# A change to a kernel

A Trainium2 kernel in raw Bass. Each change is traced through the code before it is run; then its result is given, and at the end why.

## The inputs

From the reference program:

~~~python
D_MODEL = 1024
BATCH = 1
SEQ = 1024
DEPTH = 2
CTX_LEN = 256
GRID_W = 64
D_MIX = D_MODEL
N_GROUPS = 4
GROUP_W = D_MIX // N_GROUPS
HEAD_DIM = 64
GROUP_HEADS = GROUP_W // HEAD_DIM
NORM_EPS = 1e-6
CONV_W = GROUP_W
MLA_HEADS = GROUP_HEADS
MLA_NOPE = HEAD_DIM
MLA_ROPE = HEAD_DIM // 2
MLA_QK = MLA_NOPE + MLA_ROPE
MLA_V = HEAD_DIM
MLA_W = MLA_HEADS * MLA_V
KV_RANK = D_MODEL // 8
ROPE_BASE = 10000.0
Q_BLOCK = 128
RWKV_HEADS = GROUP_HEADS
RWKV_N = HEAD_DIM
RWKV_W = GROUP_W
DECAY_LORA = 64
ICLR_LORA = 64
GATE_LORA = 128
RWKV_GN_EPS = 64e-5
RET_HEADS = GROUP_HEADS
RET_DK = HEAD_DIM
RET_DV = HEAD_DIM
RET_W = GROUP_W
RET_CHUNK = 128
RET_THETA_BASE = 10000.0
N_EXP = 16
CAP_FACTOR = 2
EXP_FF = D_MODEL
COLS_CONV = 3 * CONV_W
COLS_MLA = MLA_HEADS * MLA_QK + KV_RANK + MLA_ROPE
COLS_RWKV = 3 * RWKV_W + DECAY_LORA + ICLR_LORA + GATE_LORA
COLS_RET = 4 * RET_W
IN_COLS = COLS_CONV + COLS_MLA + COLS_RWKV + COLS_RET
~~~

The reference program's inputs, by name, type and shape:

~~~text
x: float32 [1, 1024, 1024]
c: float32 [1, 1024]
ctx: float32 [1, 256, 1024]
c_ctx: float32 [1024]
w_ada: float32 [2, 1024, 6144]
b_ada: float32 [2, 6144]
g_norm1: float32 [2, 1024]
g_norm2: float32 [2, 1024]
w_in: float32 [2, 1024, 3360]
w_out: float32 [2, 1024, 1024]
conv_w: float32 [2, 3, 256]
g_out_conv: float32 [2, 256]
g_kv_norm: float32 [2, 128]
w_uk: float32 [2, 128, 256]
w_uv: float32 [2, 128, 256]
g_q_norm: float32 [2, 96]
g_k_norm: float32 [2, 96]
g_out_mla: float32 [2, 256]
rwkv_mu: float32 [2, 1024]
rwkv_w0: float32 [2, 2, 256]
rwkv_w2: float32 [2, 2, 64, 256]
rwkv_a0: float32 [2, 2, 256]
rwkv_a2: float32 [2, 2, 64, 256]
rwkv_g2: float32 [2, 128, 256]
rwkv_k_k: float32 [2, 256]
rwkv_k_a: float32 [2, 256]
rwkv_r_k: float32 [2, 256]
g_ln_x: float32 [2, 256]
g_ret_norm: float32 [2, 256]
w_router: float32 [2, 1024, 16]
b_router: float32 [2, 16]
w_gate: float32 [2, 16, 1024, 1024]
w_up: float32 [2, 16, 1024, 1024]
w_down: float32 [2, 16, 1024, 1024]
~~~

## The kernel

This version passes the check below. Parts that the changes do not touch are left out, as marked.

~~~python
from contextlib import ExitStack
import numpy as np
import concourse.bass as bass
from concourse import mybir
ALU = mybir.AluOpType
ACT = mybir.ActivationFunctionType
F32 = mybir.dt.float32
I32 = mybir.dt.int32
U32 = mybir.dt.uint32
AX_X = mybir.AxisListType.X
P = 128
D = 1024
KT = D // P
CTX, SEQ = 256, 1024
T = CTX + SEQ
NT = T // P
NCT = CTX // P
DEPTH = 2
GRID_W = 64
EPS = 1e-6
GW = 256
HD = 64
H = 4
QK = 96
C_MLA, C_RWKV, C_RET = 768, 1312, 2336
W_MLA, W_RET = 544, 1024
NE, FF = 16, 1024
CAPX, CAPC = 2 * SEQ // NE, 2 * CTX // NE
CH = 64
# ... lines 30 to 40 left out
    def up(self, n=1):
        self.made += n
        return self.sem, n
    def at(self, k):
        return self.sem, self.base + k
# ... lines 46 to 48 left out
        self.ctx, self.nc, self.by, self.free, self.n = ctx, nc, {}, [], 0
# ... lines 50 to 74 left out
    after, from_ = i[:, None] % CH > j[None, :], i[:, None] % CH >= j[None, :]
# ... lines 76 to 132 left out
def col(v, n):
    return v.rearrange("(k p) -> p k", k=n)
# ... lines 135 to 137 left out
MOD_OUT = [(1, 0), (1, 2 * D), (1, 4 * D)]
MOD_LOADS = KT
class ModRows:
    def __init__(self, nc, g, I, sb, blocks, bank, ring):
        self.nc, self.g, self.I, self.blocks, self.bank, self.ring = nc, g, I, blocks, bank, ring
        self.n = MOD_LOADS * len(blocks)
        self.w = sb("mod_w", [P, ring, 4, 512])
        self.bias = sb("mod_b", [P, len(blocks), 512])
        self.rows = self.bias
        sg = g.sg
        self.w_in, self.b_in = [sg(f"mod_in{i}") for i in range(ring)], sg("mod_bias_in")
# ... lines 149 to 154 left out
    def load(self, sp, j):
# ... lines 156 to 159 left out
        sp.dma_start(self.w[:, j % self.ring].rearrange("p q n -> p (q n)"), self.I["w_ada"][l, k * P:(k + 1) * P, c0:c0 + 2 * D]) \
            .then_inc(*self.w_in[j % self.ring].up(16))
    def product(self, pe, j):
        b, k = divmod(j, MOD_LOADS)
        pe.wait_ge(*self.w_in[j % self.ring].at(16 * (j // self.ring + 1)))
# ... lines 165 to 170 left out
    def add_bias(self, dve, b):
# ... lines 172 to 174 left out
        self.nc.vector.tensor_tensor(self.rows[:, b], self.g.ps[:, self.bank, :], self.bias[:, b], ALU.add).then_inc(*self.used.up())
    def store(self, sp, b):
        l, c0 = self.blocks[b]
        sp.wait_ge(*self.used.at(b + 1))
        for q in range(4):
            sp.dma_start(self.g.mod[l, :, c0 + 512 * q:c0 + 512 * q + 512], self.rows[32 * q:32 * q + 2, b]).then_inc(*self.stored.up(16))
def first_weights(g):
    return g.yT[:, 4:8].rearrange("p a n -> p (a n)")[:, 0:KT * 512].rearrange("p (k n) -> p k n", k=KT)
def stage_norm1(nc, g, I, l):
    sg, ps, hT = g.sg, g.ps, g.hT
    with ExitStack() as cx:
        sb = Bufs(nc, cx, f"n{l}")
        xb = sb("xb", [P, 3, D])
        xn = sb("xn", [P, 2, D])
# ... lines 189 to 191 left out
        mc = sb("mc", [P, 2, 2, KT])
        gn = sb("gn", [P, KT])
        G = sb("G", [P, 2, KT])
# ... lines 195 to 202 left out
        x_in, small, sq, normed = [sg(f"w_slot{i}") for i in range(3)], sg("small_in"), sg("sq_done"), sg("normed")
        tr, ev_a, ev_d, coef, chain = sg("transposed"), sg("evac_a"), sg("evac_d"), sg("coef"), sg("dve_chain")
        with nc.Block() as block:
            @block.sync
            def _(sp):
                with nc.allow_non_contiguous_dma(reason="vectors into columns"):
                    if first:
                        sp.dma_start(cc[:, :, 0], col(I["c"][0], KT)).then_inc(*small.up(16))
                        sp.dma_start(cc[:, :, 1], col(I["c_ctx"], KT)).then_inc(*small.up(16))
                    else:
                        for s in range(2):
                            for w in range(2):
                                sp.dma_start(mc[:, s, w], col(g.mod[l, s, w * D:(w + 1) * D], KT)).then_inc(*small.up(16))
                    sp.dma_start(gn[:], col(I["g_norm1"][l], KT)).then_inc(*small.up(16))
                def weights(j):
                    if j >= RW:
                        sp.wait_ge(*mm.at(j - RW + 1))
                    sp.dma_start(wa[:, j % RW].rearrange("p k q n -> p k (q n)"),
                                 I["w_ada"][l].rearrange("(k p) f -> p k f", p=P)[:, 2 * j:2 * j + 2, 0:2 * D]).then_inc(*wa_in[j % RW].up(16))
                for t in range(NT):
                    if t >= 3:
                        sp.wait_ge(*normed.at(t - 2))
                    sp.dma_start(xb[:, t % 3], g.x_rows(I, l, t)).then_inc(*x_in[t % 3].up(16))
# ... lines 226 to 232 left out
                sp.dma_start(mla_weights(g), I["w_in"][l].rearrange("(k p) f -> p k f", p=P)[:, :, C_MLA:C_MLA + W_MLA]).then_inc(*pw_in.up(16))
                sp.wait_ge(*pw_in.at(16))
            n_coef = 3 if first else 2
            def evac_act(act, t):
                act.wait_ge(*tr.at(2 * t + 1))
                if first:
                    nc.scalar.copy(hT[:, 0:4, t * P:(t + 1) * P], ps[:, 2 * (t % 2), :].rearrange("p (k n) -> p k n", k=4)).then_inc(*ev_a.up())
# ... lines 240 to 248 left out
            def _(act):
# ... lines 250 to 253 left out
                for t in range(NT):
                    act.wait_ge(*x_in[t % 3].at(16 * (t // 3 + 1)))
                    if t >= 1:
                        act.wait_ge(*sq.at(t))
                    nc.scalar.activation(junk[:], xb[:, t % 3], ACT.Square, accum_out=ss[:, t:t + 1]).then_inc(*sq.up())
# ... lines 259 to 279 left out
            def _(dve):
                link = linker(dve, chain)
                def coefficients():
# ... lines 283 to 292 left out
                    for s in range(2):
                        nc.vector.scalar_tensor_tensor(G[:, s], mc[:, s, 1], 1.0, gn[:], ALU.add, ALU.mult).then_inc(*coef.up())
# ... lines 295 to 299 left out
                for t in range(NT):
                    dve.wait_ge(*sq.at(t + 1))
                    nc.vector.tensor_scalar(rs[:, t:t + 1], ss[:, t:t + 1], 1.0 / D, EPS, ALU.mult, ALU.add).then_inc(*g.vr.up())
# ... lines 303 to 305 left out
                    nc.vector.tensor_scalar(xn[:, t % 2], xb[:, t % 3], rs[:, t:t + 1], None, ALU.mult).then_inc(*normed.up())
# ... lines 307 to 316 left out
            def _(pool):
                for t in range(NT):
                    pool.wait_ge(*g.vr.at(t + 1))
                    nc.gpsimd.tensor_tensor(rs[:, t:t + 1], rs[:, t:t + 1], g.mhalf[:, 0:1], ALU.pow).then_inc(*g.rq.up())
            @block.tensor
            def _(pe):
# ... lines 323 to 331 left out
                for t in range(NT):
                    pe.wait_ge(*normed.at(t + 1))
                    for half in range(2):
                        if t >= 2:
                            pe.wait_ge(*(ev_d if half else ev_a).at(t - 1))
# ... lines 337 to 351 left out
def stage_project(nc, g, I, l, M, need_ctx):
    sg, ps, hT, yT = g.sg, g.ps, g.hT, g.yT
# ... lines 354 to 356 left out
    NG, RW = len(groups), 2
# ... lines 358 to 385 left out
    with ExitStack() as cx:
        sb = Bufs(nc, cx, f"p{l}")
# ... lines 388 to 396 left out
        w_in = [sg(f"w_slot{i}") for i in range(RW)]
# ... lines 398 to 410 left out
        def w_ready(eng, n):
            eng.wait_ge(*w_in[n % RW].at(16 * (n // RW + (1 if n % RW else 0))))
# ... lines 413 to 420 left out
        with nc.Block() as block:
            @block.sync
            def _(sp):
                for n, (c0, wd, kind, o) in enumerate(groups):
# ... lines 425 to 428 left out
                    if n:
                        sp.dma_start(w[n % RW][:, :, 0:wd], I["w_in"][l].rearrange("(k p) f -> p k f", p=P)[:, :, c0:c0 + wd]) \
                            .then_inc(*w_in[n % RW].up(16))
                    if n == 1:
                        with nc.allow_non_contiguous_dma(reason="vectors into columns"):
                            sp.dma_start(mu[:], col(I["rwkv_mu"][l], 8)).then_inc(*small.up(16))
                            for i in range(3):
                                sp.dma_start(cw[:, i], col(I["conv_w"][l, i], 2)).then_inc(*small.up(16))
                            sp.dma_start(go[:], col(I["g_out_conv"][l], 2)).then_inc(*small.up(16))
                            sp.dma_start(gm[:], col(I["g_out_mla"][l], 2)).then_inc(*small.up(16))
            @block.tensor
            def _(pe):
# ... lines 441 to 459 left out
                def product(n, j, b, x, y, first, last):
                    cols = slice(j * P, (j + 1) * P)
# ... lines 462 to 517 left out
            def _(act):
# ... lines 519 to 549 left out
                for what, n, x in items:
# ... lines 551 to 556 left out
                    if u == tok_u[0] - 1:
                        nc.scalar.activation(M[:, 6:8, y0:T], yT[:, 2:4, y0:T], ACT.Square).then_inc(*sqd.up())
                    if q == 2:
                        for i in range(2):
                            act.wait_ge(*prod.at(i + 1))
                            nc.scalar.activation(M[:, 4 + i], M[:, 2 + i], ACT.Square).then_inc(*sqd.up())
                    if q == 5:
# ... lines 564 to 568 left out
                        nc.scalar.activation(M[:, 6, y0:T], M[:, 6, y0:T], ACT.Exp, scale=-0.5).then_inc(*g.rq.up())
# ... lines 570 to 574 left out
            def _(dve):
                link = linker(dve, chain)
                def hidden_sum(i):
                    if i in (S2, S4):
                        dve.wait_ge(*sd.at(i - 1))
                    a, b, op = {S1: (token_half(hT, 0, 1), token_half(hT, 1, 1), ALU.add),
                                S2: (hsum(S1), token_half(hT, 0, 0), ALU.subtract),
                                S3: (token_half(hT, 0, 0), token_half(hT, 0, 1), ALU.subtract),
                                S4: (token_half(hT, 1, 0), hsum(S2), ALU.subtract)}[i]
# ... lines 584 to 641 left out
                def variance(r, spans, n):
                    for s in spans:
                        t0, tw = SPANS[s]
                        dve.wait_ge(*csum.at(n + s))
                        ins = nc.vector.tensor_scalar(M[:, r, t0:t0 + tw], ps[:, 6 + s % 2, 0:tw], 1.0 / GW, EPS, ALU.mult, ALU.add)
# ... lines 647 to 709 left out
            def _(pool):
                if not need_ctx:
                    nc.gpsimd.memset(M[:, 0:6, 0:CTX], 0.0).then_inc(*pad.up())
                for what, n, x in items:
# ... lines 714 to 722 left out
                    for r, c in ((1, C21), (0, C12)):
                        pool.wait_ge(*joined_at(u_of[n, x], c))
                        t = NCT + 4 * r + x
# ... lines 726 to 729 left out
def mla_weights(g):
    return g.yT[:, 4:8].rearrange("p a n -> p (a n)")[:, 0:KT * W_MLA].rearrange("p (k n) -> p k n", k=KT)
def stage_project_mla(nc, g, I, l, S, need_ctx):
    sg, ps, hT = g.sg, g.ps, g.hT
    QT, KTr, V = S["QT"], S["KT"], S["V"]
    w = mla_weights(g)
    HALF = W_MLA // 2
    LAT = slice(384, 512)
    with ExitStack() as cx:
        sb = Bufs(nc, cx, f"m{l}")
        ZB = 4
        z = sb("z", [P, ZB, W_MLA])
# ... lines 742 to 751 left out
        sq = sb("sq", [P, 2, 8, QK])
        s8 = sb("s8", [P, 2, 8])
        ra = sb("ra", [P, 8, 32])
        rb = sb("rb", [P, 8, 32])
        small, tabs_in, chain = sg("small_in"), sg("mla_tabs"), sg("dve_chain")
        zm, ze = [sg("mm_done"), sg("pm_first")], [sg("pm_rows"), sg("pm_first_rows")]
# ... lines 758 to 763 stand in the diff
            return need_ctx or t >= NCT
        def heads_of(t):
            return slice(0 if has_q(t) else 4, 8)
        def n_queries(t):
            return sum(has_q(u) for u in range(t))
        def n_latent(t):
            return 2 * t if t else 1
        def n_head(k):
            return min(k + 2, NT) + k + 1
# ... lines 773 to 778 stand in the diff
                sp.dma_start(wkv[:, GW:2 * GW], I["w_uv"][l]).then_inc(*small.up(16))
                sp.wait_ge(*ones.at(1))
                for i, name in enumerate(("g_q_norm", "g_k_norm")):
                    sp.dma_start(grow[:, i], row(I[name][l])[:, 64:96]).then_inc(*tabs_in.up(16))
# ... lines 783 to 788 stand in the diff
                        mod.load(sp, j)
                    for b in range(len(MOD_PREP)):
                        mod.store(sp, b)
                    sp.wait_ge(*mod.stored.at(64 * len(MOD_PREP)))
            @block.scalar
            def _(act):
                def rows_out(t, a):
                    act.wait_ge(*zm[1 - a].at(t + 1 if a else n_queries(t + 1)))
                    lo = 0 if a == 0 else HALF if has_q(t) else LAT.start
                    hi = HALF if a == 0 else W_MLA
                    nc.scalar.copy(z[:, t % ZB, lo:hi], ps[:, ZBANK[a], 0:hi - lo]).then_inc(*ze[1 - a].up())
                def latent_squares(t):
# ... lines 801 to 803 left out
                    nc.scalar.activation(junk[:], z[:, t % ZB, LAT], ACT.Square, accum_out=st[:, t, 0:1]).then_inc(*sqd.up())
                def latent_out(t):
# ... lines 806 to 810 left out
                    nc.scalar.activation(cT[:, t % 2], ps[:, 0, 0:P], ACT.Copy, scale=gkv[:, 0:1]).then_inc(*cte.up())
                def row_squares(t):
# ... lines 813 to 815 left out
                    if has_q(t):
                        act.wait_ge(*ze[1].at(n_queries(t + 1)))
                        nc.scalar.activation(q[:, 0:4, 0:64], zz[:, 0:256].rearrange("p (h d) -> p h d", h=4), ACT.Square)
                        nc.scalar.activation(q[:, 0:4, 64:96], zz[:, 256:384].rearrange("p (h d) -> p h d", h=4), ACT.Square)
                    nc.scalar.activation(q[:, 4:8, 64:96], zz[:, 512:544].unsqueeze(1).broadcast_to([P, 4, 32]), ACT.Square)
                def keys_values(t):
# ... lines 822 to 824 left out
                    nc.scalar.activation(sq[:, t % 2, 4:8, 0:64], ps[:, b, 0:256].rearrange("p (h d) -> p h d", h=4), ACT.Square) \
                        .then_inc(*hsq.up())
                def put_out(t):
                    if t == 0:
                        act.wait_ge(*tabs_in.at(80))
                    for i, dst in enumerate((QT, KTr)):
                        if i == 1 or has_q(t):
# ... lines 832 to 843 stand in the diff
                        put_out(j - 3)
                    if j < NT:
                        if has_q(j):
                            rows_out(j, 0)
# ... lines 848 to 853 stand in the diff
                def latent_variance(t):
                    dve.wait_ge(*sqd.at(t + 1))
                    nc.vector.tensor_scalar(st[:, t, 1:2], st[:, t, 0:1], 1.0 / P, EPS, ALU.mult, ALU.add).then_inc(*g.vr.up())
                def latent(t):
                    dve.wait_ge(*g.rq.at(n_latent(t)))
                    dve.wait_ge(*ze[0].at(t + 1))
                    if t >= 2:
                        dve.wait_ge(*ctd.at(t - 1))
                    nc.vector.tensor_scalar(cn[:, t % 2], z[:, t % ZB, LAT], st[:, t, 1:2], None, ALU.mult).then_inc(*cnd.up())
                def head_variance(t):
# ... lines 864 to 866 left out
                    nc.vector.tensor_scalar(s, s, 1.0 / QK, EPS, ALU.mult, ALU.add).then_inc(*g.vr.up())
                def normed(t):
# ... lines 869 to 874 left out
                    if has_q(t):
                        dve.wait_ge(*ze[1].at(n_queries(t + 1)))
# ... lines 877 to 881 left out
                def rotated(t):
# ... lines 883 to 888 left out
                    for i in range(0 if has_q(t) else 1, 2):
                        ins = nc.vector.tensor_tensor(q[:, 4 * i:4 * i + 4, 64:96], q[:, 4 * i:4 * i + 4, 64:96],
                                                      grow[:, i].unsqueeze(1).broadcast_to([P, 4, 32]), ALU.mult)
                        if i == 0 or t >= NCT:
                            link(ins)
                    if t >= NCT:
                        r = rope[:, t - NCT]
                        nc.vector.tensor_tensor(ra[:], q[:, :, 64:96], r[:, 0].unsqueeze(1).broadcast_to([P, 8, 32]), ALU.mult)
                        q5 = q[:, :, 64:96].rearrange("p h (a s f) -> p h a s f", a=2, s=2)
                        b5 = rb[:].rearrange("p h (a s f) -> p h a s f", a=2, s=2)
                        r5 = r[:, 1].rearrange("p (a s f) -> p a s f", a=2, s=2)
                        for s in range(2):
                            ins = nc.vector.tensor_tensor(b5[:, :, :, s], q5[:, :, :, 1 - s],
                                                          r5[:, :, s].unsqueeze(1).broadcast_to([P, 8, 2, 8]), ALU.mult)
# ... lines 903 to 909 stand in the diff
                    if j >= 2:
# ... lines 911 to 923 stand in the diff
                        nc.gpsimd.tensor_tensor(st[:, j, 1:2], st[:, j, 1:2], g.mhalf[:, 0:1], ALU.pow).then_inc(*g.rq.up())
                    if j >= 1:
# ... lines 926 to 931 stand in the diff
                    if a:
                        if t >= 1:
# ... lines 934 to 939 stand in the diff
                        ins = nc.tensor.matmul(ps[:, ZBANK[a], 0:hi - lo], hT[:, k, t * P:(t + 1) * P], w[:, k, lo:hi],
                                               start=(k == 0), stop=(k == KT - 1))
                    ins.then_inc(*zm[1 - a].up())
                def latent_turned(t):
                    pe.wait_ge(*cnd.at(t + 1))
                    if t >= 1:
                        pe.wait_ge(*cte.at(t))
                    nc.tensor.transpose(ps[:, 0, 0:P], cn[:, t % 2], g.ident).then_inc(*ctd.up())
# ... lines 948 to 955 left out
                def heads(t):
                    pe.wait_ge(*qkd.at(t + 1))
                    for i in range(0 if has_q(t) else 1, 2):
                        n = t if i else n_queries(t)
                        if n:
                            pe.wait_ge(*ev[i].at(n))
# ... lines 962 to 974 stand in the diff
                        keys_values(j - 1)
                    if mod and 2 <= j < NT:
                        mod.product(pe, 2 * j - 4)
                        mod.product(pe, 2 * j - 3)
        sg.settle()
def stage_mla_attend(nc, g, I, l, S, need_ctx):
    sg, ps, yT = g.sg, g.ps, g.yT
    QT, KTr, V = S["QT"], S["KT"], S["V"]
    SCALE = QK ** -0.5
    qtiles = list(range(0 if need_ctx else NCT, NT))
    units = [(t, h, NCT if t < NCT else NT) for t in qtiles for h in range(H)]
# ... lines 986 to 1000 left out
    with ExitStack() as cx:
        sb = Bufs(nc, cx, f"a{l}")
# ... lines 1003 to 1018 left out
        with nc.Block() as block:
            @block.sync
            def _(sp):
                sp.dma_start(first_weights(g), I["w_in"][l].rearrange("(k p) f -> p k f", p=P)[:, :, 0:512]).then_inc(*pw_in.up(16))
                sp.wait_ge(*pw_in.at(16))
            @block.tensor
            def _(pe):
# ... lines 1026 to 1034 left out
                def turn(u, i):
# ... lines 1036 to 1041 left out
                    for k in range(nk):
                        ins = nc.tensor.transpose(ps[:, TB, k * P:(k + 1) * P], pr[:, u % NP, (k0 + k) * P:(k0 + k + 1) * P], g.ident)
# ... lines 1044 to 1057 left out
                def outputs(k):
                    pe.wait_ge(*ote.at(k + 1))
                    nc.tensor.transpose(ps[:, OB, P:2 * P], ot[:, k % 2], g.ident).then_inc(*otr.up())
                def mixed(n):
                    pe.wait_ge(*od.at(min(2 * n + 3, 2 * NQ)))
                    pe.wait_ge(*ote.at(min(2 * n + 3, 2 * NQ)))
                    for i in range(2):
                        ins = nc.tensor.transpose(ps[:, OB, (2 + i) * P:(3 + i) * P], o[:, n % 2, i * P:(i + 1) * P], g.ident)
# ... lines 1066 to 1110 left out
            def _(act):
                for s in range(NU + 8):
# ... lines 1113 to 1122 left out
                    if s < NU:
# ... lines 1124 to 1126 left out
                        nc.scalar.activation(pr[:, s % NP, 0:units[s][2] * P], src, ACT.Exp, bias=mx[:, s % 2, 1:2], scale=SCALE,
                                             accum_out=rs[:, s // 2 % 4, s % 2:s % 2 + 1]).then_inc(*ex.up())
# ... lines 1129 to 1134 left out
def load_rwkv_params(sp, g, I, l, R, done):
    with g.nc.allow_non_contiguous_dma(reason="vectors into columns"):
        for d in range(2):
            sp.dma_start(R["w0"][:, d], col(I["rwkv_w0"][l, d], 2)).then_inc(*done.up(16))
            sp.dma_start(R["a0"][:, d], col(I["rwkv_a0"][l, d], 2)).then_inc(*done.up(16))
            sp.dma_start(R["wa2"][0:64, d], I["rwkv_w2"][l, d]).then_inc(*done.up(16))
            sp.dma_start(R["wa2"][64:128, d], I["rwkv_a2"][l, d]).then_inc(*done.up(16))
        for name, n in (("rwkv_k_k", "kk"), ("rwkv_k_a", "ka"), ("rwkv_r_k", "rk"), ("g_ln_x", "gln")):
            sp.dma_start(R[n][:], col(I[name][l], 2)).then_inc(*done.up(16))
    sp.dma_start(R["g2"][:], I["rwkv_g2"][l]).then_inc(*done.up(16))
    sp.wait_ge(*done.at(16 * RWKV_LOADS))
def stage_retention(nc, g, I, l, R_rwkv, need_ctx):
    sg, ps, yT = g.sg, g.ps, g.yT
    t_first = 0 if need_ctx else NCT
    with ExitStack() as cx:
        sb = Bufs(nc, cx, f"r{l}")
# ... lines 1151 to 1159 left out
        G = sb("G", [P, NT, GW])
# ... lines 1161 to 1170 left out
        on = sb("on", [P, 2, GW])
# ... lines 1172 to 1176 left out
        with nc.Block() as block:
            @block.sync
            def _(sp):
# ... lines 1180 to 1194 left out
                with nc.allow_non_contiguous_dma(reason="vectors into columns"):
                    sp.dma_start(gr[:], col(I["g_ret_norm"][l], 2)).then_inc(*small.up(16))
# ... lines 1197 to 1250 left out
            def _(act):
# ... lines 1252 to 1261 left out
                def weighed_keys(t):
# ... lines 1263 to 1267 left out
                    for d in range(2):
                        for h in range(H):
                            ins = nc.scalar.activation(kz[:, t % 2, d, h * HD:(h + 1) * HD], qk[:, t % 2, 4 + h], ACT.Copy,
                                                       scale=ze[:, d, h * HD:h * HD + 1])
# ... lines 1272 to 1309 left out
        sg.settle(stage_over=False)
# ... lines 1311 to 1316 left out
        with nc.Block() as block:
# ... lines 1318 to 1364 left out
            def _(dve):
# ... lines 1366 to 1374 left out
                def variance(n):
                    dve.wait_ge(*sqd.at(n + 1))
                    link(nc.vector.tensor_reduce(s4[:, n % 2], sq[:, n % 2].rearrange("p (h d) -> p h d", h=H), AX_X, ALU.add))
                    nc.vector.tensor_scalar(s4[:, n % 2], s4[:, n % 2], 1.0 / HD, EPS, ALU.mult, ALU.add).then_inc(*g.vr.up())
                def gated(n):
# ... lines 1380 to 1385 left out
                    nc.vector.tensor_tensor(on_, on_, G[:, tiles[n]], ALU.mult).then_inc(*od.up())
# ... lines 1387 to 1397 left out
            def _(pool):
# ... lines 1399 to 1411 left out
                for n in range(N):
# ... lines 1413 to 1415 left out
                    nc.gpsimd.tensor_tensor(s4[:, n % 2], s4[:, n % 2], g.mhalf[:, 0:H], ALU.pow).then_inc(*g.rq.up())
            @block.scalar
            def _(act):
                def put_out(n):
                    t = tiles[n]
                    act.wait_ge(*ytr.at(n + 1))
                    for i in range(2):
                        ins = nc.scalar.activation(yT[:, 6 + i, t * P:(t + 1) * P], ps[:, TB[n % 2], i * P:(i + 1) * P], ACT.Copy,
                                                   scale=gr[:, i:i + 1])
                    ins.then_inc(*ye.up())
                for n in range(N):
# ... lines 1427 to 1429 left out
                    nc.scalar.activation(sq[:, n % 2], ps[:, OB[n % 2], 0:GW], ACT.Square).then_inc(*sqd.up())
# ... lines 1431 to 1439 left out
def stage_rwkv_prep(nc, g, I, l, R, p):
    sg, ps, M = g.sg, g.ps, R["M"]
    A, G, E, KK, KS = *(R[n] for n in ("A", "G", "E", "KK")), R["KS"][p]
# ... lines 1443 to 1464 left out
    with nc.Block() as block:
# ... lines 1466 to 1478 left out
        def _(pe):
# ... lines 1480 to 1521 left out
            for n in range(DB - 1):
                for d in range(2):
                    j, cols = step(d, n)
# ... lines 1525 to 1528 left out
                    nc.tensor.matmul(ps[:, RING[d][n % 2], 0:NB * (cols.stop - cols.start)].rearrange("p (b n) -> p b n", b=NB), spread[:, j],
                                     AD[:, d, :, cols], start=True, stop=True).then_inc(*rm[d].up())
# ... lines 1531 to 1533 left out
        def _(act):
# ... lines 1535 to 1538 left out
            def affine(d, n):
                act.wait_ge(*acted.at(n))
                nc.scalar.activation(E[d][:], A[d][:], ACT.Identity, bias=R["oka"][:, p:p + 1], scale=R["ka"][:, p:p + 1]).then_inc(*kad.up())
            act.wait_ge(*wm.at(1))
            sigmoid(SG[0], (0, 1), R["w0"][:, 0, p:p + 1])
            nc.scalar.activation(KK[:], k, ACT.Square, scale=R["kk"][:, p:p + 1]).then_inc(*sqd.up())
# ... lines 1545 to 1557 left out
            nc.scalar.activation(KS[:], KS[:], ACT.Exp, scale=-0.5).then_inc(*g.rq.up())
            for d in range(2):
                act.wait_ge(*gxd.at(d + 1))
                nc.scalar.activation(KR[d][:, 0], GX[d][:], ACT.Exp, scale=LWC).then_inc(*exd.up())
                act.wait_ge(*gd.at(d + 1))
                nc.scalar.activation(KR[d][:, 1], G[d][:], ACT.Exp, scale=LWC).then_inc(*exd.up())
                nc.scalar.activation(BK[d][:, 0], G[d][:], ACT.Exp, scale=-LWC).then_inc(*exd.up())
# ... lines 1565 to 1571 left out
        def _(dve):
# ... lines 1573 to 1619 left out
            for n in range(DB - 1):
                for d in range(2):
                    j, cols = step(d, n)
# ... lines 1623 to 1628 left out
                for d in range(2):
                    j, cols = step(d, n)
# ... lines 1631 to 1638 left out
def stage_rwkv_scan(nc, g, I, l, R, p, need_ctx):
    sg, ps, M, yT = g.sg, g.ps, R["M"], g.yT
# ... lines 1641 to 1644 left out
    HALF = [slice(0, CH), slice(CH, P)]
    with ExitStack() as cx:
        sb = Bufs(nc, cx, f"s{l}{p}")
# ... lines 1648 to 1674 left out
        with nc.Block() as block:
# ... lines 1676 to 1878 left out
            def _(act):
# ... lines 1880 to 1885 left out
                def x_out(d, s, v):
                    act.wait_ge(*xm[d].at(s * NLV + v + 1))
                    nc.scalar.copy(X[d][:].rearrange("p u n -> p (u n)"), ps[:, LV[d], 0:P]).then_inc(*xe[d].up())
# ... lines 1889 to 1905 left out
def stage_rwkv_out(nc, g, I, l, R, need_ctx):
    sg, ps, M = g.sg, g.ps, R["M"]
# ... lines 1908 to 1912 left out
    with ExitStack() as cx:
        sb = Bufs(nc, cx, f"ro{l}")
# ... lines 1915 to 1917 left out
        w_in = sg("small_in")
# ... lines 1919 to 1988 left out
def stage_out(nc, g, I, l, need_ctx):
    sg, ps, yT = g.sg, g.ps, g.yT
    tiles = list(range(0 if need_ctx else NCT, NT))
    with ExitStack() as cx:
        sb = Bufs(nc, cx, f"o{l}")
        rows = sb("rows", [P, 2, 3, D])
        gn = sb("gn", [P, D])
# ... lines 1996 to 2006 left out
        mod = ModRows(nc, g, I, sb, MOD_OUT, 6, 6) if l == 0 else None
# ... lines 2008 to 2010 left out
        w_in, small, x_in, chain = sg("w_slot2"), sg("small_in"), [sg(f"w_slot{i}") for i in range(2)], sg("dve_chain")
        om, xd, sqd, hd, tr, te = sg("mm_done"), sg("coef"), sg("sq_done"), sg("normed"), sg("transposed"), sg("evac_a")
        lm, lgd, exd, afd, at, ae = sg("ro_lm"), sg("ro_lg"), sg("ro_ex"), sg("ro_aff"), sg("ro_at"), sg("ro_ae")
        xs, hs = [sg(f"out_slot{i}") for i in range(2)], [sg(f"out_slot{2 + i}") for i in range(2)]
        with nc.Block() as block:
# ... lines 2016 to 2051 left out
            def _(pe):
# ... lines 2053 to 2079 left out
                def by_expert(n):
                    pe.wait_ge(*afd.at(n + 1))
                    nc.tensor.transpose(ps[0:NE, 7, P:2 * P], ex[:], g.ident).then_inc(*at.up())
# ... lines 2083 to 2100 left out
            def _(dve):
# ... lines 2102 to 2105 left out
                def rows_out(n):
                    s = 1 if tiles[n] < NCT else 0
                    dve.wait_ge(*om.at(n + 1))
                    dve.wait_ge(*x_in[n % 2].at(16 * (n // 2 + 1)))
# ... lines 2110 to 2113 left out
                def second_norm(n):
                    s = 1 if tiles[n] < NCT else 0
                    dve.wait_ge(*sqd.at(n + 1))
                    nc.vector.tensor_scalar(st[:, 1:2], st[:, 0:1], 1.0 / D, EPS, ALU.mult, ALU.add).then_inc(*g.vr.up())
# ... lines 2118 to 2148 left out
            def _(act):
                N = len(tiles)
                for n in range(N + 1):
                    if n < N:
# ... lines 2153 to 2155 left out
                        nc.scalar.activation(junk[:], xo[:, n % 2], ACT.Square, accum_out=st[:, 0:1]).then_inc(*sqd.up())
                    if n >= 1:
                        act.wait_ge(*lgd.at(n))
                        nc.scalar.activation(ex[:], lg[:], ACT.Exp, accum_out=st[:, 3:4]).then_inc(*exd.up())
                    if n < N:
                        act.wait_ge(*tr.at(n + 1))
                        nc.scalar.copy(hT2[:].rearrange("p k n -> p (k n)"), bank(ps, 4, D)).then_inc(*te.up())
# ... lines 2163 to 2168 left out
def load_expert_part(sp, g, I, l, j):
    name, e = MOE_PARTS[j]
    half, c = divmod(int(name[1]), 2) if name[0] == "d" else (int(name[1]) - 1, int(name[2]) - 1)
    src = I[{"g": "w_gate", "u": "w_up", "d": "w_down"}[name[0]]][l, e].rearrange("(k p) f -> p k f", p=P)
    sp.dma_start(g.moe_w[:, j % MOE_RW], src[:, 4 * half:4 * half + 4, 512 * c:512 * c + 512]).then_inc(*g.sg(f"w_slot{j % MOE_RW}").up(16))
def stage_topk(nc, g, I, l, need_ctx):
    sg, ps = g.sg, g.ps
    HALF = SEQ // 2
    NP = 64 + NE if need_ctx else 32 + NE
    A, B, C = slice(0, NE), slice(32, 32 + NE), slice(64, 64 + NE)
    t0 = float(CTX if need_ctx else 0)
    with ExitStack() as cx:
        sb = Bufs(nc, cx, f"k{l}")
# ... lines 2182 to 2189 left out
        with nc.Block() as block:
# ... lines 2191 to 2227 left out
            def _(pe):
# ... lines 2229 to 2231 left out
                nc.tensor.transpose(ps[:, 0, NP:2 * NP], idf[:], g.ident[0:NP, 0:NP]).then_inc(*tr.up())
# ... lines 2233 to 2240 left out
def stage_moe(nc, g, I, l, need_ctx):
    sg, ps = g.sg, g.ps
# ... lines 2243 to 2248 left out
    with ExitStack() as cx:
        sb = Bufs(nc, cx, f"e{l}")
# ... lines 2251 to 2261 left out
        w_in = [sg(f"w_slot{i}") for i in range(RW)]
        ga, sc = [sg(f"moe_gather{b}") for b in range(2)], sg("moe_scatter")
        pm, td, xsd, tcd, cd = sg("moe_pm"), sg("moe_wsum"), sg("moe_xsum"), sg("moe_part"), sg("moe_join")
        xtr, xte, hs, hd, htr, he, dm, yd = (sg(n) for n in ("moe_xtr", "moe_xte", "moe_silu", "moe_hid", "moe_htr", "moe_hte", "moe_dm", "moe_ye"))
# ... lines 2266 to 2279 left out
        def quarter_in(eng, name, e):
            j = PART_AT[name, e]
            eng.wait_ge(*w_in[j % RW].at(16 * (j // RW)))
# ... lines 2283 to 2290 left out
        with nc.Block() as block:
            @block.sync
            def _(sp):
                sp.dma_start(rows[:], row(g.mod[l, 0, 5 * D:6 * D])).then_inc(*small.up(16))
# ... lines 2295 to 2309 left out
            def _(pool):
                def gather(e):
                    if e >= 2:
                        pool.wait_ge(*xtr.at(2 * (e - 2) + 2))
# ... lines 2314 to 2346 left out
            def _(pe):
                def x_transposes(e, half):
# ... lines 2349 to 2356 left out
                    ins.then_inc(*xtr.up())
# ... lines 2358 to 2437 left out
                for e in range(NE):
# ... lines 2439 to 2451 left out
                    for half in range(2):
                        pe.wait_ge(*he.at(2 * e + half + 1))
# ... lines 2454 to 2474 left out
            def _(act):
                link = linker(act, achain)
                def x_copy(e, half):
                    act.wait_ge(*xtr.at(2 * e + half + 1))
                    nc.scalar.copy(xT[:, e % 2, 4 * half:4 * half + 4].rearrange("p k n -> p (k n)"), ps[:, C_]).then_inc(*xte.up())
# ... lines 2480 to 2511 left out
                for e in range(NE):
# ... lines 2513 to 2530 left out
                    for half in range(2):
                        act.wait_ge(*htr.at(2 * e + half + 1))
                        nc.scalar.copy(hT2[:, 4 * half:4 * half + 4].rearrange("p k n -> p (k n)"), ps[:, C_ + half]).then_inc(*he.up())
# ... lines 2534 to 2536 left out
            def _(dve):
# ... lines 2538 to 2571 left out
                def hidden(e, n):
                    dve.wait_ge(*hs.at(2 * e + n + 1))
                    h = slice(512 * n, 512 * n + 512)
# ... lines 2575 to 2586 left out
                for e in range(NE):
# ... lines 2588 to 2600 left out
                    nc.vector.scalar_tensor_tensor(ye[:], bank(ps, YB, D), g.gate[:, 0, e:e + 1], rows[:], ALU.mult, ALU.mult).then_inc(*yd.up())
# ... lines 2602 to 2616 left out
def build(nc, I, C, out, dbg=None):
# ... lines 2618 to 2624 left out
    g.mod = dram("mod_rows", [DEPTH, 2, 6 * D])
    g.x = dram("x_rows", [T, D])
    g.h2 = dram("h2_rows", [T, D])
    g.zt = dram("z_rows", [T, W_RET])
    g.C, g.out = C, out
    def x_rows(I, l, t):
        if l == 0:
            return I["ctx"][0, t * P:(t + 1) * P] if t < NCT else I["x"][0, (t - NCT) * P:(t - NCT + 1) * P]
        return g.x[t * P:(t + 1) * P]
    g.x_rows = x_rows
# ... lines 2635 to 2637 left out
    with ExitStack() as ctx:
        g.sg = Signals(ctx, nc)
        fixed = Bufs(nc, ctx, "all")
        g.ps = ctx.enter_context(nc.psum_tensor("ps", [P, 8, 512], F32))
        tabs = fixed("tabs", [P, 3, P])
        g.ident, g.ones, g.blk = tabs[:, 0], tabs[:, 1], tabs[:, 2]
# ... lines 2644 to 2648 left out
        g.mhalf = fixed("mhalf", [P, 8])
# ... lines 2650 to 2653 left out
        with nc.Block() as block:
            @block.vector
            def _(dve):
                nc.vector.memset(g.mhalf[:], -0.5)
                nc.vector.memset(g.aff[:], -1.0)
            @block.sync
            def _(sp):
                for n, name in enumerate(("ident", "ones", "blk")):
                    sp.dma_start(tabs[:, n], C[name]).then_inc(*small.up(16))
                sp.dma_start(g.sel[:], C["sel"]).then_inc(*small.up(16))
                sp.wait_ge(*small.at(64))
        g.sg.settle()
        for l in range(DEPTH):
            need_ctx = l < DEPTH - 1
            with ExitStack() as lay:
                g.yT = lay.enter_context(nc.sbuf_tensor(f"yT{l}", [P, KT, T], F32))
                M = g.M = lay.enter_context(nc.sbuf_tensor(f"M{l}", [P, 8, T], F32))
# ... lines 2671 to 2677 stand in the diff
                            stage_project_mla(nc, g, I, l, S, need_ctx)
                            stage_mla_attend(nc, g, I, l, S, need_ctx)
                        stage_project(nc, g, I, l, M, need_ctx)
                    sb = Bufs(nc, mix, f"rw{l}")
                    R = dict(M=M, w0=sb("w0", [P, 2, 2]), a0=sb("a0", [P, 2, 2]), wa2=sb("wa2", [P, 2, GW]),
                             kk=sb("kk", [P, 2]), ka=sb("ka", [P, 2]), oka=sb("oka", [P, 2]), rk=sb("rk", [P, 2]), gln=sb("gln", [P, 2]),
                             g2=sb("g2", [P, GW]),
# ... lines 2685 to 2688 left out
                    for p in range(2):
                        with ExitStack() as pr:
                            tb = Bufs(nc, pr, f"rp{l}{p}")
                            wide = tb("wide", [P, 8, T])
                            R["G"], R["reset"], R["KK"] = [wide[:, 0], wide[:, 1]], wide[:, 2], wide[:, 4]
# ... lines 2694 to 2707 left out
_INS = ['x', 'c', 'ctx', 'c_ctx', 'w_ada', 'b_ada', 'g_norm1', 'g_norm2', 'w_in', 'w_out', 'conv_w', 'g_out_conv', 'g_kv_norm',
        'w_uk', 'w_uv', 'g_q_norm', 'g_k_norm', 'g_out_mla', 'rwkv_mu', 'rwkv_w0', 'rwkv_w2', 'rwkv_a0', 'rwkv_a2', 'rwkv_g2',
        'rwkv_k_k', 'rwkv_k_a', 'rwkv_r_k', 'g_ln_x', 'g_ret_norm', 'w_router', 'b_router', 'w_gate', 'w_up', 'w_down']
def kernel(**inputs):
# ... lines 2712 to 2716 left out
    arrays, I, C = {}, {}, {}
# ... lines 2718 to 2720 left out
        I[name] = nc.dram_tensor(f"in_{name}_dram", a.shape, _mybir.dt.from_np(a.dtype), kind="ExternalInput").ap()
# ... lines 2722 to 2724 left out
    out = nc.dram_tensor("out_0_dram", (1, SEQ, D), F32, kind="ExternalOutput").ap()
# ... lines 2726 to 2728 left out
~~~

## The check

Each version is built for the chip and then run in the instruction-level simulator with its race detector on. The run must end, and the outputs must be finite and agree with the reference within bounds. A version can fail by a data race, a semaphore race, a deadlock, NaN or inf, wrong values, a read of memory that it has not written, or a refusal by the build. The simulator fills memory that was never written with NaN and refuses most reads of bytes that still belong to an earlier tile. The race detector takes semaphore waits and drains, with what follows from them, as order. Queue order serves between TensorE's matmuls and transposes, except in the row-tile case below; on another engine it does not order a compute instruction's write after an earlier compute instruction's read, whatever the distance. It also counts as data races, when nothing orders them, two engines on one PSUM bank and 32-partition quadrant, reads included; two matmuls from different row tiles of one tiling mode into one bank and quadrant; and two Pool instructions in which different Q7 cores both read or both write the same 16 partitions, the cores being counted from each operand's start partition. A wait on an engine's compute instruction covers its earlier compute instructions. Most reads of SBUF or PSUM bytes last written under another tensor's name are refused, padding included.

## Change 1, to the kernel above

~~~diff
--- before.py
+++ after.py
@@ -758,6 +758,19 @@
         sqd, cnd, ctd, cte, kvd, scaled = sg("sq_done"), sg("normed"), sg("mla_ct"), sg("mla_cte"), sg("mla_kv"), sg("mla_gath")
         hsq, qkd, tr, ev = sg("mla_kvr"), sg("mla_qk"), [sg("transposed"), sg("mla_ktr")], [sg("evac_a"), sg("mla_ke")]
         ones = sg("coef")
+        fused = l > 0
+        if fused:
+            xb = sb("xb", [P, 3, D])
+            xn = sb("xn", [P, 2, D])
+            xjunk = sb("xjunk", [P, D])
+            xss = sb("xss", [P, NT])
+            xrs = sb("xrs", [P, NT])
+            mc = sb("mc", [P, 2, 2, KT])
+            gn = sb("gn", [P, KT])
+            G = sb("G", [P, 2, KT])
+            x_in, w_in, c_in = [sg(f"w_slot{i}") for i in range(3)], [sg("nx_weights0"), sg("nx_weights1")], sg("nx_columns")
+            xsq, xvr, xrq, xnd, xtr = sg("nx_squares"), sg("nx_mean"), sg("nx_root"), sg("nx_scaled"), sg("nx_turned")
+            xea, xed, xcd = sg("nx_evac_a"), sg("nx_evac_d"), sg("nx_coef")
         mod = ModRows(nc, g, I, sb, MOD_PREP, 4, 3) if l == 0 else None
         ZBANK, KV = (6, 7), (1, 5)
         def has_q(t):
@@ -773,6 +786,22 @@
         with nc.Block() as block:
             @block.sync
             def _(sp):
+                def x_load(t):
+                    if t >= 3:
+                        sp.wait_ge(*xnd.at(t - 2))
+                    sp.dma_start(xb[:, t % 3], g.x_rows(I, l, t)).then_inc(*x_in[t % 3].up(16))
+                if fused:
+                    x_load(0)
+                    with nc.allow_non_contiguous_dma(reason="vectors into columns"):
+                        for s in range(2):
+                            for a in range(2):
+                                sp.dma_start(mc[:, s, a], col(g.mod[l, s, a * D:(a + 1) * D], KT)).then_inc(*c_in.up(16))
+                        sp.dma_start(gn[:], col(I["g_norm1"][l], KT)).then_inc(*c_in.up(16))
+                    x_load(1)
+                    wsrc = I["w_in"][l].rearrange("(k p) f -> p k f", p=P)[:, :, C_MLA:C_MLA + W_MLA]
+                    for a, cols in ((1, slice(HALF, W_MLA)), (0, slice(0, HALF))):
+                        sp.dma_start(w[:, :, cols], wsrc[:, :, cols]).then_inc(*w_in[a].up(16))
+                    x_load(2)
                 with nc.allow_non_contiguous_dma(reason="vectors into columns"):
                     sp.dma_start(gkv[:], col(I["g_kv_norm"][l], 1)).then_inc(*small.up(16))
                 sp.dma_start(wkv[:, 0:GW], I["w_uk"][l]).then_inc(*small.up(16))
@@ -783,6 +812,8 @@
                     with nc.allow_non_contiguous_dma(reason="vectors into columns"):
                         sp.dma_start(gcol[0:64, i:i + 1], I[name][l][0:64].rearrange("(p a) -> p a", a=1)).then_inc(*tabs_in.up(16))
                 sp.dma_start(rope[:], g.C["rope_m"].rearrange("(t p) (c f) -> p t c f", p=P, c=2)).then_inc(*tabs_in.up(16))
+                for t in range(3, NT if fused else 3):
+                    x_load(t)
                 if mod:
                     mod.load_bias(sp)
                     for j in range(mod.n):
@@ -832,12 +863,32 @@
                             act.wait_ge(*tr[i].at(t + 1 if i else n_queries(t + 1)))
                             nc.scalar.activation(dst[0:QK, :, t * P:(t + 1) * P], ps[0:QK, 2 + i, :].rearrange("p (h d) -> p h d", h=4),
                                                  ACT.Copy, scale=gcol[0:QK, i:i + 1]).then_inc(*ev[i].up())
+                def x_squares(t):
+                    act.wait_ge(*x_in[t % 3].at(16 * (t // 3 + 1)))
+                    if t >= 1:
+                        act.wait_ge(*xsq.at(t))
+                    nc.scalar.activation(xjunk[:], xb[:, t % 3], ACT.Square, accum_out=xss[:, t:t + 1]).then_inc(*xsq.up())
+                def x_out(t):
+                    act.wait_ge(*xtr.at(2 * t + 1))
+                    if t == 0:
+                        act.wait_ge(*xcd.at(2))
+                    s = 1 if t < NCT else 0
+                    for k in range(4):
+                        ins = nc.scalar.activation(hT[:, k, t * P:(t + 1) * P], ps[:, 4, k * P:(k + 1) * P],
+                                                   ACT.Identity, bias=mc[:, s, 0, k:k + 1], scale=G[:, s, k:k + 1])
+                    ins.then_inc(*xea.up())
+                if fused:
+                    x_squares(0)
+                    x_squares(1)
+                    x_out(0)
                 for j in range(NT + 3):
                     if j < NT:
                         if j >= ZB:
                             act.wait_ge(*scaled.at(j - ZB + 1))
                         rows_out(j, 1)
                         latent_squares(j)
+                    if fused and j + 1 < NT:
+                        x_out(j + 1)
                     if 1 <= j <= NT:
                         latent_out(j - 1)
                     if j >= 3:
@@ -848,6 +899,8 @@
                         row_squares(j)
                     if 1 <= j <= NT:
                         keys_values(j - 1)
+                    if fused and j + 2 < NT:
+                        x_squares(j + 2)
             @block.vector
             def _(dve):
                 link = linker(dve, chain)
@@ -903,7 +956,29 @@
                         link(ins)
                         ins = nc.vector.tensor_tensor(q[:, :, 64:96], ra[:], rb[:], ALU.add)
                     ins.then_inc(*qkd.up())
+                def x_scaled(t):
+                    dve.wait_ge(*xsq.at(t + 1))
+                    nc.vector.tensor_scalar(xrs[:, t:t + 1], xss[:, t:t + 1], 1.0 / D, EPS, ALU.mult, ALU.add).then_inc(*xvr.up())
+                    dve.wait_ge(*xrq.at(t + 1))
+                    if t >= 2:
+                        dve.wait_ge(*xtr.at(2 * (t - 1)))
+                    nc.vector.tensor_scalar(xn[:, t % 2], xb[:, t % 3], xrs[:, t:t + 1], None, ALU.mult).then_inc(*xnd.up())
+                def x_out(t):
+                    dve.wait_ge(*xtr.at(2 * t + 2))
+                    s = 1 if t < NCT else 0
+                    for k in range(4, 8):
+                        ins = nc.vector.tensor_scalar(hT[:, k, t * P:(t + 1) * P], ps[:, 4, (k - 4) * P:(k - 3) * P],
+                                                      G[:, s, k:k + 1], mc[:, s, 0, k:k + 1], ALU.mult, ALU.add)
+                    ins.then_inc(*xed.up())
                 nc.vector.memset(gcol[64:QK], 1.0).then_inc(*ones.up())
+                if fused:
+                    x_scaled(0)
+                    dve.wait_ge(*c_in.at(80))
+                    for s in range(2):
+                        nc.vector.scalar_tensor_tensor(G[:, s], mc[:, s, 1], 1.0, gn[:], ALU.add, ALU.mult).then_inc(*xcd.up())
+                    dve.wait_ge(*xcd.at(2))
+                    x_scaled(1)
+                    x_out(0)
                 for j in range(NT + 2):
                     if j < NT:
                         latent_variance(j)
@@ -911,13 +986,23 @@
                         rotated(j - 2)
                     if j < NT:
                         latent(j)
+                    if fused and j + 1 < NT:
+                        x_out(j + 1)
                     if 1 <= j <= NT:
                         head_variance(j - 1)
                         normed(j - 1)
+                    if fused and j + 2 < NT:
+                        x_scaled(j + 2)
                     if mod and j in (5, 9):
                         mod.add_bias(dve, j // 4 - 1)
             @block.gpsimd
             def _(pool):
+                def x_root(t):
+                    pool.wait_ge(*xvr.at(t + 1))
+                    nc.gpsimd.tensor_tensor(xrs[:, t:t + 1], xrs[:, t:t + 1], g.mhalf[:, 0:1], ALU.pow).then_inc(*xrq.up())
+                if fused:
+                    x_root(0)
+                    x_root(1)
                 for j in range(NT + 1):
                     if j < NT:
                         pool.wait_ge(*g.vr.at(n_latent(j)))
@@ -926,6 +1011,8 @@
                         hh = heads_of(j - 1)
                         pool.wait_ge(*g.vr.at(n_head(j - 1)))
                         nc.gpsimd.tensor_tensor(s8[:, (j - 1) % 2, hh], s8[:, (j - 1) % 2, hh], g.mhalf[:, hh], ALU.pow).then_inc(*g.rq.up())
+                    if fused and j + 2 < NT:
+                        x_root(j + 2)
             @block.tensor
             def _(pe):
                 def project(t, a):
@@ -934,6 +1021,15 @@
                             pe.wait_ge(*ze[0].at(t))
                     elif n_queries(t):
                         pe.wait_ge(*ze[1].at(n_queries(t)))
+                    if fused:
+                        pe.wait_ge(*xea.at(t + 1))
+                        pe.wait_ge(*xed.at(t + 1))
+                        if a == 1 and t == 0:
+                            pe.wait_ge(*w_in[1].at(16))
+                            if not has_q(0):
+                                pe.wait_ge(*w_in[0].at(16))
+                        if a == 0 and n_queries(t) == 0:
+                            pe.wait_ge(*w_in[0].at(16))
                     lo = 0 if a == 0 else HALF if has_q(t) else LAT.start
                     hi = HALF if a == 0 else W_MLA
                     for k in range(KT):
@@ -962,13 +1058,30 @@
                         for h in range(4):
                             ins = nc.tensor.transpose(ps[0:QK, 2 + i, h * P:(h + 1) * P], qk[:, t % 2, 4 * i + h], g.ident)
                         ins.then_inc(*tr[i].up())
+                def x_turned(t, half):
+                    if half == 0:
+                        pe.wait_ge(*xnd.at(t + 1))
+                        if t:
+                            pe.wait_ge(*xed.at(t))
+                    else:
+                        pe.wait_ge(*xea.at(t + 1))
+                    for k in range(4):
+                        ins = nc.tensor.transpose(ps[:, 4, k * P:(k + 1) * P], xn[:, t % 2, (4 * half + k) * P:(4 * half + k + 1) * P], g.ident)
+                    ins.then_inc(*xtr.up())
+                if fused:
+                    x_turned(0, 0)
+                    x_turned(0, 1)
                 for j in range(NT + 3):
                     if j < NT:
                         project(j, 1)
+                    if fused and j + 1 < NT:
+                        x_turned(j + 1, 0)
                     if 1 <= j <= NT:
                         latent_turned(j - 1)
                     if j >= 3:
                         heads(j - 3)
+                    if fused and j + 1 < NT:
+                        x_turned(j + 1, 1)
                     if j < NT and has_q(j):
                         project(j, 0)
                     if 1 <= j <= NT:
@@ -2671,7 +2784,8 @@
                 with ExitStack() as mix:
                     with ExitStack() as norm:
                         g.hT = norm.enter_context(nc.sbuf_tensor(f"hT{l}", [P, KT, T], F32))
-                        stage_norm1(nc, g, I, l)
+                        if l == 0:
+                            stage_norm1(nc, g, I, l)
                         with ExitStack() as mla:
                             sb = Bufs(nc, mla, f"mla{l}")
                             S = dict(QT=M[:, 0:H], KT=M[:, H:2 * H], V=sb("V", [P, NT, H, HD]))
~~~

### Trace

**Step 1. The hunks in order.**
- Names: for `l > 0`, new SBUF tiles `xb`, `xn`, `xjunk`, `xss`, `xrs`, `mc`, `gn`, `G`, the semaphores `w_slot0..2`, and eleven `nx_*` semaphores.
- SP: `x_load`, five column loads on `c_in`, two column pieces of `w` on `w_in`, then loads 3..9.
- ACT: `x_squares`, `x_out` (hT 0:4 from bank 4).
- DVE: `x_scaled`, coefficients, `x_out` (hT 4:8 from bank 4).
- Pool: `x_root` on `xrs`.
- PE: waits in `project`, and `x_turned` into bank 4.
- Build: `stage_norm1` runs only for `l == 0`.

**Step 2. Space.** The fused tiles take 12288 + 8192 + 4096 + 40 + 40 + 128 + 32 + 64 = 24880 bytes per partition. They exist only at l = 1, where `mod` is None. At l = 0, `ModRows(..., 4, 3)` has `w` of 3·4·512·4 = 24576 bytes. `2 * j - 3` reaches 15 at j = 9, so there are 16 products, two blocks, and a bias of 4096 bytes. That 28672 is larger than 24880, and the printed tiles around it do not depend on l. The l = 0 build bounds this one.

**Step 3. What went with stage_norm1 at l = 1?** It loaded `mla_weights(g)` and filled hT.
- The weights now come from two DMAs, columns 272..543 on `w_in[1]` and 0..271 on `w_in[0]`.
- At l = 1 `need_ctx` is False, so `has_q(0)` is False. `project(0, 1)` reads columns 384..543 and waits for both pieces.
- The first `a == 0` call is t = 2, with `n_queries(2) == 0`, and waits for `w_in[0]` too.
- Every byte of `w` is written under `yT1` before it is read.
- Rows of hT for all ten tiles are written below. `g.mod[1]` and `g.x` come from earlier stages, as for the removed call.

**Step 4. Are the x slots safe?** `x_load(3)` waits `xnd.at(1)`, `x_load(5)` waits `xnd.at(3)`, `x_load(9)` waits `xnd.at(7)`, which is tile 6 in the same slot 0. `x_scaled(6)` itself waited `xsq.at(7)`, so ACT's read is over as well. Each `x_in` semaphore has one DMA in flight: tile 3's increment on slot 0 is issued only after tile 0's 16 was consumed. ACT waits 16·(t // 3 + 1): 16 at t = 0, 32 at t = 3, 64 at t = 9. `c_in` gets five increments of 16 and is waited at 80, the full sum. Neither DMA count can be met early by a mixture.

**Step 5. The xn slots and small columns.** `x_scaled(2)` waits `xtr.at(2)`, both halves of tile 0; `x_scaled(9)` waits `xtr.at(16)`, both halves of tile 7. `xrs` column t goes DVE, `xvr`, Pool, `xrq`, DVE. `xss` is ordered by `xsq`. `xjunk` is overwritten only after `xsq.at(t)`. `G` is read by DVE after `dve.wait_ge(*xcd.at(2))` and by ACT after the same count; `mc` follows, since DVE waited for `c_in` first. Step by step, no reader precedes its writer.

**Step 6. Can bank 4 collide?** The PSUM page of the Trainium skill says any two engines on one bank and quadrant collide, reads included. Other uses printed are 6 and 7, 1 and 5, 0, and 2 and 3; the mod bank 4 exists only at l = 0.
- PE half 0 of t waits `xed.at(t)`.
- ACT reads after `xtr.at(2t + 1)`.
- PE half 1 waits `xea.at(t + 1)`.
- DVE reads after `xtr.at(2t + 2)`.
- Half 0 of t + 1 waits DVE's `xed.at(t + 1)`.

The increments hang on the last of four instructions, which covers the earlier ones. Only one engine holds the bank at a time.

**Step 7. Deadlock at the start?** SP's first three loads do not wait. ACT squares 0 and 1. DVE scales 0 through Pool root 0, takes `c_in` and builds G, then scales 1 through root 1. PE turns (0,0); ACT evacuates; PE turns (0,1); DVE evacuates; `project(0, 1)` starts. SP's `ones.at(1)` is met by a memset that DVE issues before any wait of this block. The start unwinds.

**Step 8. A middle trip, j = 5.**
- PE `project(5, 1)` needs x_out(5), done in trip 4 on ACT and DVE.
- `x_turned(6, 0)` needs `xnd.at(7)`, DVE's `x_scaled(6)` at the end of trip 4, which needs ACT's `x_squares(6)` at the end of its trip 4. That follows ACT `keys_values(3)`, fed by PE at the end of PE trip 4, already issued.
- ACT `x_out(6)` precedes `latent_out(4)`; PE likewise issues `x_turned(6, 0)` before `latent_turned(4)`.
- PE `heads(2)` needs `rotated(2)`, DVE trip 4.
- DVE `x_out(6)` follows `latent(5)`; it needs `x_turned(6, 1)`, behind `heads(2)`, whose inputs are older.
- Pool `x_root(6)` at the end of trip 4 needs the mean from DVE at the end of trip 4.

No wait points to a later trip. The old `g.vr` and `g.rq` counts stay, because the new ones use `xvr` and `xrq`.

**Step 9. The last trips.** At j = 7 `x_squares(9)`, `x_root(9)` and `x_scaled(9)` run; at j = 8 tile 9 is turned and evacuated; at j = 9 no x call is left. PE's `project(9, 1)` needs 10 on both evacuations, and 10 come.

**Step 10. Operands and values.** Pool touches only SBUF. DVE's `x_out` takes one PSUM tensor and two fp32 [P, 1] scalars; ACT takes bias and scale columns from SBUF. Both compute G·xn + shift, with s = 1 for tiles under NCT, matching `mc[:, s, 0]` as shift and `mc[:, s, 1]` as scale. PE's stationary reads are fp32 slices of 128 columns, and four fit the 512 of bank 4.

**Step 11. Semaphore supply.** Eleven names are added, and the allocator in `Signals` is left out; nothing printed shows a shortage.

**Step 12. Weighing.** No fault was found. The riskiest new access is the three-engine sharing of bank 4, closed by `pe.wait_ge(*xea.at(t + 1))` and `pe.wait_ge(*xed.at(t))`. The remaining doubt is the unseen allocator and the waits on left-out lines. The forecast is that the version passes.

Verdict before the run: it passes the check (chance of passing: 85 in 100).

### Result

The version passed the check.

## Why change 1 passed

A near version failed with a semaphore race:

~~~text
SemaphoreRace: PE (I-19898) waits for semaphore $105 signal3 >= 194, which can be met by SP (I-19145) (incremented it to 194) and also by SP (I-19146) (incremented it to 210): on hardware the wait may pass after either.
~~~

From that version to this one:

~~~diff
--- before.py
+++ after.py
@@ -769,5 +769,5 @@
             gn = sb("gn", [P, KT])
             G = sb("G", [P, 2, KT])
-            x_in, w_in, c_in = [sg(f"w_slot{i}") for i in range(3)], sg("nx_weights"), sg("nx_columns")
+            x_in, w_in, c_in = [sg(f"w_slot{i}") for i in range(3)], [sg("nx_weights0"), sg("nx_weights1")], sg("nx_columns")
             xsq, xvr, xrq, xnd, xtr = sg("nx_squares"), sg("nx_mean"), sg("nx_root"), sg("nx_scaled"), sg("nx_turned")
             xea, xed, xcd = sg("nx_evac_a"), sg("nx_evac_d"), sg("nx_coef")
@@ -800,6 +800,6 @@
                     x_load(1)
                     wsrc = I["w_in"][l].rearrange("(k p) f -> p k f", p=P)[:, :, C_MLA:C_MLA + W_MLA]
-                    for cols in (slice(HALF, W_MLA), slice(0, HALF)):
-                        sp.dma_start(w[:, :, cols], wsrc[:, :, cols]).then_inc(*w_in.up(16))
+                    for a, cols in ((1, slice(HALF, W_MLA)), (0, slice(0, HALF))):
+                        sp.dma_start(w[:, :, cols], wsrc[:, :, cols]).then_inc(*w_in[a].up(16))
                     x_load(2)
                 with nc.allow_non_contiguous_dma(reason="vectors into columns"):
@@ -1026,7 +1026,9 @@
                         pe.wait_ge(*xed.at(t + 1))
                         if a == 1 and t == 0:
-                            pe.wait_ge(*w_in.at(16))
+                            pe.wait_ge(*w_in[1].at(16))
+                            if not has_q(0):
+                                pe.wait_ge(*w_in[0].at(16))
                         if a == 0 and n_queries(t) == 0:
-                            pe.wait_ge(*w_in.at(32))
+                            pe.wait_ge(*w_in[0].at(16))
                     lo = 0 if a == 0 else HALF if has_q(t) else LAT.start
                     hi = HALF if a == 0 else W_MLA
~~~

The place where this could most easily have broken is the pair of weight loads, which SP issues with no wait between them. In the near version both increment the one `sg("nx_weights")`, and PE waits `w_in.at(16)`, half of the total of 32. The message shows this: the wait for >= 194 can be met by SP's increment to 194 or by the one to 210, 16 and 32 above a base of 178.

Here each piece has its own semaphore: `.then_inc(*w_in[a].up(16))` on `nx_weights0` or `nx_weights1`. `pe.wait_ge(*w_in[1].at(16))` can therefore be met only by the load of columns 272..543, which holds the 384..543 that `project(0, 1)` reads. `w_in[0]` is waited for as well, since `has_q(0)` is False at l = 1.

The deciding rule comes from the message: a wait must not be satisfiable by an increment that it did not count and that is ordered neither after the wait nor after the increments that it counted. The Trainium skill's page on DMA agrees: with two DMAs in flight on one semaphore, the later one's early engine completions can fill the count, so it asks for one semaphore per in-flight slot. `c_in` does share one semaphore among five loads, but its only wait is for the full 80.

The trace in hindsight. The forecast was right. Step 3 comes nearest to the deciding point: it names the two semaphores and the waits on both, but only to show that the weights are written before they are read. Step 4 tests counts for `x_in` and `c_in` and leaves `w_in` out, so the risk that broke the near version was never put as a question. Steps 6 to 9, on bank 4 and the wait order, are consistent with the pass. The result settles the doubt of step 11 about semaphore supply and what steps 3 and 12 left to unprinted lines, for the build and the simulator; a run on the chip is not run.

To carry over. When a change splits one load into several DMAs issued without a wait between them, check for each wait below the full total that its semaphore belongs to one in-flight DMA alone.
